# A change to a kernel

A Trainium2 kernel in raw Bass. Each change is traced through the code before it is run; then its result is given, and at the end why.

## The inputs

From the reference program:

~~~python
D_MODEL = 1024
BATCH = 1
SEQ = 256
DEPTH = 2
N_MIXERS = 2
D_PLE = 256
D_FF = 2816
RMS_EPS = 1e-6
SSD_EXPAND = 2
SSD_D_INNER = SSD_EXPAND * D_MODEL
SSD_HEAD_DIM = 64
SSD_HEADS = SSD_D_INNER // SSD_HEAD_DIM
SSD_GROUPS = 8
SSD_D_STATE = 128
SSD_CONV = 5
SSD_CHUNK = 128
SSD_BC = SSD_GROUPS * SSD_D_STATE
SSD_CONV_DIM = SSD_D_INNER + 4 * SSD_BC
SSD_IN_DIM = SSD_D_INNER + SSD_CONV_DIM + 2 * SSD_HEADS
GRID_W = 64
NA_HEAD_DIM = 64
NA_HEADS = D_MODEL // NA_HEAD_DIM
NA_WIN_ROWS = 8
NA_WIN_COLS = 16
NA_QBLOCK_COLS = 16
NA_KBLOCK_COLS = NA_QBLOCK_COLS + NA_WIN_COLS
NA_RPB_ROWS = 2 * NA_WIN_ROWS - 1
NA_RPB_COLS = 2 * NA_WIN_COLS - 1
N_SSD_LAYERS = (DEPTH + 1) // 2
N_NA_LAYERS = DEPTH // 2
DEPTH_2 = 1
HEAD_DIM = 64
N_HEADS_SB = 8
N_HEADS_FOX = 8
N_HEADS_MOBA = 8
BRANCH_WIDTH = 8 * HEAD_DIM
N_BRANCH = 3
D_FF_2 = 4 * D_MODEL
Q_BLOCK = 128
MOBA_BLOCK = 256
MOBA_TOPK = 3
MOBA_Q_CHUNK = 32
NEG_INF = -1e30
FORGET_BIAS_INIT = 2.0
def setup_inputs(seed=0):
    out = dict(first_inputs(seed))
    for name, value in second_inputs(seed + 1).items():
        if name != "x":
            out[name + "_2"] = value
    return out
def setup_inputs(seed=0):
    import zlib
    import numpy as np
    out = dict(_drawn_inputs(seed))
    spreads = {}
    factors = {'ffn1_norm': 4.668,
     'ffn2_norm': 7.13,
     'ple_norm': 27.648,
     'ple_post_norm': 21.557,
     'ssd_d': 7.285,
     'ssd_norm': 4.05,
     'na_q_norm': 24.889,
     'na_k_norm': 28.426,
     'na_rpb': 64.0,
     'norm_mix_2': 7.272,
     'norm_mlp_2': 17.704,
     'norm_final_2': 7.432,
     'b_forget_2': 2.8}
    for name, (base, spread) in spreads.items():
        noise = np.random.default_rng([zlib.crc32(name.encode()), seed]).standard_normal(out[name].shape)
        drawn = base * np.exp(spread * noise) if base else spread * noise
        out[name] = __import__('jax').numpy.asarray(drawn.astype(out[name].dtype))
    for name, factor in factors.items():
        out[name] = (out[name] * factor).astype(out[name].dtype)
    return out
~~~

## The kernel

This version passes the check below. Parts that the changes do not touch are left out, as marked.

~~~python
# ... lines 1 to 3 stand in the diff
from concourse import mybir
F32 = mybir.dt.float32
F32R = mybir.dt.float32r
ALU = mybir.AluOpType
ACT = mybir.ActivationFunctionType
AX = mybir.AxisListType.X
P = 128
D = 1024
EPS = 1e-6
BIG = 1e30
# ... lines 14 to 20 stand in the diff
C_CM = C_REL + 384
C_NA = C_CM + 128
# ... lines 23 to 58 left out
GROUPS = {
    "t_sums": "cum cumT dtm fcum fgm", "t_scores": "nscore tscore", "t_turned": "npT tturn xT", "t_values": "values tval",
    "a_gates": "aexp dtabs dtexp dtln lnd ct fabs fexp fln", "a_exp": "nexp texp sexp", "a_turned": "pt s2",
    "a_softplus": "spabs spexp spln", "a_split": "oThi oShi mixhi m_hi pThi", "a_nonlinear": "relu ftmp sig psig",
    "v_gates": "fgT dtT zs dt dta dtadd dtpos nml later fgadd lsg cq yms qgain pms", "v_max": "nmax tmax", "v_recip": "nrec trec",
# ... lines 64 to 70 stand in the diff
    def __init__(self, sems, known):
        self.sems, self.known = sems, known
        self.noted, self.count = {}, {}
    def sig(self, name, *key, by=1):
        sem = SEMAPHORE.get(name, name)
        self.count[sem] = self.count.get(sem, 0) + by
        self.noted[(name,) + key] = self.count[sem]
        return self.sems[sem], by
    def at(self, name, *key):
        return SEMAPHORE.get(name, name), self.known[(name,) + key] if self.known else 0
class Lane:
    def __init__(self, e, sems):
        self.e, self.sems, self.met, self.n, self.ready = e, sems, {}, 0, 0
    def wait_ge(self, name, value):
        if self.met.get(name, 0) < value:
            self.e.wait_ge(self.sems[name], value)
            self.met[name] = value
# ... lines 88 to 92 left out
class Names:
    def __init__(self, make):
        self.make, self.held = make, {}
    def __getitem__(self, name):
        if name not in self.held:
            self.held[name] = self.make(name)
        return self.held[name]
def f(x):
    return x.bitcast(F32)
def flat(x):
    return x.rearrange("p a b -> p (a b)")
def wsrc(w, k0, nk, c0, nc_):
# ... lines 105 to 118 stand in the diff
        for c in range(11):
            if extra is not None and c in (0, 2):
                p.add(("pproj", extra, c // 2), [wsrc(dr["ple_w_proj"][extra], 0, 2, c * 256, 512)], 2, 512)
# ... lines 122 to 138 stand in the diff
                p.add(("pgate", i, c, k), [wsrc(dr["ple_w_gate"][i], 4 * k, 4, c * 512, 512)], 4, 512)
    ffn(0, dr["ffn1_w_gu"][0], dr["ffn1_w_down"][0])
    w = dr["ssd_w_in"][0]
    p.add(("dt",), [wsrc(w, 0, 8, 8192, 64)], 8, 64)
    for label in SSD_TILES:
        if label[0] == "bc":
            base = 4096 + 2048 * label[2] + label[1] * P
            p.add(label, [wsrc(w, 0, 8, base, P), wsrc(w, 0, 8, base + 1024, P)], 8, 256)
# ... lines 147 to 176 left out
    for c in range(8):
        for k in range(2):
            p.add(("mup", c, k), [wsrc(dr["w_up_2"][0], 4 * k, 4, c * 512, 512)], 4, 512)
    for c in range(2):
        for y in range(8):
            p.add(("mdown", c, y), [wsrc(dr["w_down_2"][0], 4 * y, 4, c * 512, 512)], 4, 512)
    return p
SSD_TILES = [label for g in range(7) for label in (("z", g), ("x", g), ("bc", g, 0), ("bc", g, 1))]
# ... lines 185 to 191 stand in the diff
QUARTERS = ((0, 0), (0, 1), (1, 0), (1, 1))
QK_COL = (0, 1536, 3080)
GCOL = [PR_N, PR_N + 8, PR_N + 16, PR_N + 24, PR_N + 32, PR_N + 40, PR_N + 48, PR_N + 56, PR_MIX2, PR_MLP2]
def part(label, t, c, nco=2):
    return ("w_rel",) + label if t == 1 and c == nco - 1 else ("part",) + label + (t, c)
class Rot:
    def __init__(self, *ids):
        self.ids, self.i, self.held = ids, 0, set()
    def take(self):
        while True:
            b = self.ids[self.i % len(self.ids)]
            self.i += 1
            if b not in self.held:
                self.held.add(b)
                return b
# ... lines 207 to 213 left out
    for what, x in uses:
# ... lines 215 to 249 left out
    for what, m in three_steps():
# ... lines 251 to 268 left out
        elif what in ("logs", "sums"):
# ... lines 270 to 273 left out
def half(label, t):
    return (("w_rel",) if t else ("half",)) + label
def pair(c):
# ... lines 277 to 286 left out
def programs(dr, mem, banks, plan, ev):
    sig, at = ev.sig, ev.at
# ... lines 289 to 294 left out
    ss, ms, rs = st[:, 0:4], st[:, 4:6], st[:, 6:8]
    tile = plan.index
# ... lines 297 to 318 stand in the diff
        return st[:, 33 + 2 * (r % 2) + t:34 + 2 * (r % 2) + t]
    rsb = hwb[:, 0:256]
# ... lines 321 to 336 left out
    def named(label):
        return ("w_rel",) + label
# ... lines 339 to 356 left out
    def slot(label, j):
# ... lines 358 to 360 left out
    def block(label, j):
        return 2 * label[1] + j if label[0] == "x" else 16 + 16 * label[2] + 8 * j + label[1]
# ... lines 363 to 377 left out
    def itself(g, t):
        F0, B1, _, _ = weights(g)
# ... lines 380 to 382 left out
    def across(g, d):
        F0, B1, _, _ = weights(g)
        return B1[:, :, 0:P] if d else F0[:, :, P:256]
    def before_weights(g):
        if g == len(PREP) + 1:
            return ("w_rel",) + SSD_TILES[-1]
# ... lines 389 to 392 left out
    def sync(S):
        e = S.e
# ... lines 395 to 412 stand in the diff
                S.wait_ge(*at("y", 7))
            e.dma_start(mem["pT"][:, :, :], dr["pT"][i]).then_inc(*sig("d_pt", i, by=16))
# ... lines 415 to 421 stand in the diff
        def begin(n, i):
            ks = OPENING[n][i]
            k, z = ks[0], ks[-1] + 1
            slot = wview("raw", n)
            for c, src in enumerate(plan.tiles[n][0]):
                e.dma_start(slot[:, k:z, 256 * c:256 * c + 256], src[:, k:z, :]).then_inc(*sig(f"d_k{n}{i}", by=16))
        def residual(t, c):
            e.dma_start(h[:, t, chunk(c)], xsrc[:, t, chunk(c)]).then_inc(*sig(f"d_x{t}{c}", by=16))
# ... lines 430 to 432 left out
        residual(0, 1)
        residual(1, 1)
# ... lines 435 to 441 stand in the diff
                table()
# ... lines 443 to 445 left out
        for t in range(2):
            for c in range(2):
                S.wait_ge(*at("out", t, c))
                e.dma_start(outd[:, t, chunk(c)], xn[:, t, chunk(c)]).then_inc(*sig("d_out", t, c, by=16))
        S.wait_ge(*at("d_out", 1, 1))
        e.nop()
    def tensor(T):
# ... lines 453 to 461 left out
        def take(*label):
            n = T.n
            T.n += 1
            if tile[label] != n:
                raise ValueError(label)
            T.wait_ge(*at("w_hi", n))
            T.wait_ge(*at("w_lo", n))
            return wview("whi", n), wview("wlo", n)
        def featmajor(out, hi, lo, j, rhi, rlo, nk=8):
            for k in range(nk):
                mm(out, hi[:, k, j:j + P], rhi[:, k, :], k == 0, False)
                mm(out, hi[:, k, j:j + P], rlo[:, k, :], False, False)
                last = mm(out, lo[:, k, j:j + P], rhi[:, k, :], False, k == nk - 1)
            return last
        def tokmajor(outs, hi, lo, xhi, xlo, k0, nk, first, final, xw=None):
            for k in range(nk):
                for t in range(2):
# ... lines 479 to 489 left out
                    for o, z in cols:
                        last = mm(o, xl, hi[:, k, z], False, final and k == nk - 1)
# ... lines 492 to 501 left out
        def token_block(la, lb, bs, xhi, xlo, xw=None, between=None):
# ... lines 503 to 506 left out
        def token_half(x, label, bs, xhi, xlo, xw=None):
# ... lines 508 to 510 left out
            for t in range(2):
                for k in range(4):
# ... lines 513 to 520 left out
                    last = mm(banks[bs[t]], xl, hi[:, k, :], False, kk == 7)
                if x or t:
                    last.then_inc(*sig(*(half(label, t) if x else named(label))))
        def first_block(r, la, lb, bs, late=True):
            clear(*bs)
            for x, label in enumerate((la, lb)):
                hi, lo = take(*label)
                for t in range(2):
# ... lines 529 to 533 left out
                    for k in range(4):
                        T.wait_ge(*at("hTlo", r, t, 4 * x + k))
                        last = mm(banks[bs[t]], hTlo[:, 4 * x + k, t * P:(t + 1) * P], hi[:, k, :], False, 4 * x + k == 7)
# ... lines 537 to 540 left out
        def opening_block(la, lb, bs):
# ... lines 542 to 547 left out
            for x, label in enumerate((la, lb)):
# ... lines 549 to 553 left out
                for k in range(4):
# ... lines 555 to 557 left out
                    for t in range(2):
# ... lines 559 to 565 left out
                        last = mm(banks[bs[t]], xh, lo[:, k, :], False, 4 * x + k == 7)
                        if k == 3 and (t or x):
                            last.then_inc(*sig(*(half(label, t) if x else named(label))))
        def closing_block(labels, bs, xhi, xlo, first):
            held, k0 = [], first
            for label in labels:
                hi, lo = take(*label)
                held.append((label, hi, lo, k0))
                k0 += hi.shape[1]
            for t in range(2):
                for i, (label, hi, lo, kk) in enumerate(held):
                    nk = hi.shape[1]
                    for k in range(nk):
                        xh, xl = (y[:, kk + k, t * P:(t + 1) * P] for y in (xhi, xlo))
                        mm(banks[bs[t]], xh, hi[:, k, :], kk + k == 0, False)
                        mm(banks[bs[t]], xh, lo[:, k, :], False, False)
                        last = mm(banks[bs[t]], xl, hi[:, k, :], False, kk + k + 1 == k0)
                    if t:
                        last.then_inc(*sig(*named(label)))
                    elif i == len(held) - 1:
                        last.then_inc(*sig(*half(label, 0)))
# ... lines 587 to 590 left out
        def down(name, xhi, xlo, tiles, r, turn_last):
# ... lines 592 to 603 left out
        def ffn(i, r, extra=None):
            fa, aThi, aTlo = mem["fa"], mem["aThi"], mem["aTlo"]
# ... lines 606 to 627 left out
        def mixed_down(i, r, turn_last):
            aThi, aTlo, dThi = mem["aThi"], mem["aTlo"], mem["dThi"]
            tok = (slice(0, P), slice(P, 256))
            def block_of(k, t):
                return aThi[:, k, tok[t]], aTlo[:, k, tok[t]]
            def difference(j, x):
                return dThi[:, j, x, :], dTlo(j)[:, x, :]
            def three_products(b, stationary, hi, lo, start, stop):
                xh, xl = stationary
# ... lines 637 to 696 stand in the diff
            def turn_a(c):
# ... lines 698 to 714 left out
        def ple_first(i, c, between=None):
# ... lines 716 to 720 left out
            for t in range(2):
                for k in range(2):
# ... lines 723 to 725 left out
                    last = mm(banks[6 + t], xl, hi[:, k, :], False, k == 1)
# ... lines 727 to 753 left out
        def raw_tiles():
# ... lines 755 to 761 left out
            def raw(name, k):
# ... lines 763 to 808 left out
            def sums():
                o = banks[6]
                clear(6)
                T.wait_ge(*at("d_c2"))
                T.wait_ge(*at("dta"))
                ones = one.to_broadcast([P, P])
                mm(o[:, 0:32], U, dta[:, 0, 0:32], True, True)
                mm(o[:, 32:64], LO, dta[:, 0, 32:64], True, False)
                mm(o[:, 32:64], ones, dta[:, 1, 32:64], False, True)
                mm(o[:, 64:96], U, dta[:, 1, 0:32], True, False)
                mm(o[:, 64:96], ones, dta[:, 0, 0:32], False, True)
                mm(o[:, 96:128], LO, dta[:, 1, 32:64], True, True).then_inc(*sig("cum"))
                empties[6] = ("nml",)
                clear(7)
                for u, (t, d) in enumerate(UNITS):
                    done = mm(banks[7][0:32, u * P:u * P + P], dta[:, t, 32 * d:32 * d + 32], (U, LO)[d], True, t == d)
                    if t != d:
                        done = mm(banks[7][0:32, u * P:u * P + P], dta[:, 1 - t, 32 * d:32 * d + 32], ones, False, True)
                done.then_inc(*sig("cumT"))
                empties[7] = ("ct",)
# ... lines 829 to 1156 left out
            def sums():
                b = thbank["sums"]
                clear(b)
                T.wait_ge(*at("lsg"))
                mm(banks[b][:, 0:8], U, lsg[:, 0, :], True, True)
                mm(banks[b][:, 8:16], U, lsg[:, 1, :], True, False)
                mm(banks[b][:, 8:16], one.to_broadcast([P, P]), lsg[:, 0, :], False, True).then_inc(*sig("fcum"))
                empties[b] = ("cq",)
# ... lines 1165 to 1280 left out
    def scalar(A):
# ... lines 1282 to 1284 left out
        def copy(out, in_, **kw):
            return e.activation(out, in_, ACT.Identity, **kw)
        def ahead(m):
# ... lines 1288 to 1297 stand in the diff
            n = A.n
            A.n += 1
            if tile[label] != n:
                raise ValueError(label)
            ahead(n + NSPL - hold)
# ... lines 1303 to 1329 left out
        def down(name, tiles, r):
# ... lines 1331 to 1339 left out
        def ffn(i, r, extra=None):
            fa, aThi = mem["fa"], mem["aThi"]
# ... lines 1342 to 1348 stand in the diff
                    A.wait_ge(*at("dsum", i, c - 2))
                copy(mem["araw"][:, c % 2, :], b).then_inc(*sig("araw", i, c))
                copy(aThi[:, 2 * c, 0:P], b[:, 0:P])
                copy(aThi[:, 2 * c + 1, :], b[:, 256:512]).then_inc(*sig("aThi", i, c))
            def high_d(c):
                A.wait_ge(*at("dsum", i, c))
                d = mem["dsum"][:, c % 2, :]
# ... lines 1356 to 1378 stand in the diff
                else:
                    late_quarters(r)
            for c in range(11):
# ... lines 1382 to 1384 left out
                take("up", i, c, 0)
# ... lines 1386 to 1389 left out
                take("up", i, c, 1)
                for t in range(2):
                    A.wait_ge(*at(*half(("up", i, c, 1), t)))
                    A.wait_ge(*at("rs", r, t))
# ... lines 1394 to 1400 stand in the diff
            def high_a(c):
                for t in range(2):
                    A.wait_ge(*at("turn_m", c, t))
                    copy(mem["mThi"][:, 4 * c:4 * c + 4, t * P:(t + 1) * P], split4(banks[4 + t])).then_inc(*sig("mThi", c, t))
            for c in range(8):
# ... lines 1406 to 1409 left out
                for t in range(2):
                    A.wait_ge(*at(*half(("mup", c, 1), t)))
# ... lines 1412 to 1414 left out
                    act(mem["fm"][:, t, :], banks[pair(c)[t]], ACT.Relu, scale=rstd(9, t)).then_inc(*sig("relu", c, t))
            for _ in down(("mdown",), 8, 10):
                high_a(7)
        def ple_load(i):
            A.wait_ge(*at("d_pt", i))
            copy(mem["pThi"][:, :, :], mem["pT"][:, :, :]).then_inc(*sig("pThi", i))
# ... lines 1421 to 1446 left out
        def ssd():
# ... lines 1448 to 1463 left out
            def fetch(n):
                src = bass.AP(dr["cum"].tensor, dr["cum"].offset + (n % 2 * 64 + n // 2 * 4) * P, [[0, P], [32 * P, 2], [1, 4 * P]])
# ... lines 1466 to 1468 left out
                elif n >= 2:
                    last = n - (2 if n < HALVES else 3)
# ... lines 1471 to 1671 left out
        def three():
# ... lines 1673 to 1749 left out
            mix = mem["mix"]
# ... lines 1751 to 1795 left out
        e.dma_start(rows[:, 64:128], dr["ssd_a_log"].rearrange("a b c -> a (b c)").partition_broadcast(P)).then_inc(*sig("d_r", 1, by=16))
        e.dma_start(rows[:, 160:168], dr["b_forget_2"].partition_broadcast(P)).then_inc(*sig("d_r", 3, by=16))
# ... lines 1798 to 1807 left out
        e.dma_start(mem["row"][:, :], dr["norm_final_2"].rearrange("(a d) -> a d", a=1).partition_broadcast(P)).then_inc(*sig("d_row", 2, by=16))
        mlp()
    def vector(V):
        e = V.e
        def tt(out, a, b, op):
            return e.tensor_tensor(out, a, b, op)
        def stt(out, a, s, b, op0, op1):
            return e.scalar_tensor_tensor(out, a, s, b, op0, op1)
        def ahead(m):
            while V.ready < min(m, len(plan.tiles)):
# ... lines 1818 to 1824 stand in the diff
            V.n += 1
            if tile[label] != n:
                raise ValueError(label)
            ahead(n + NSPL - hold)
# ... lines 1829 to 1831 left out
        def low(r, t, c):
            V.wait_ge(*at("hThi", r, t, 4 * c + 3))
            for i in range(4):
                k = 4 * c + i
                hi, lo = (x[:, k, t * P:(t + 1) * P] for x in turned_into(r))
                stt(lo, banks[turn_bank(r, t, c)][:, i * P:(i + 1) * P], prm[:, GCOL[r] + k:GCOL[r] + k + 1], f(hi), ALU.mult, ALU.subtract).then_inc(*sig("hTlo", r, t, k))
# ... lines 1838 to 1845 left out
        def residual(r, t, c, event, b, scalar):
            V.wait_ge(*at(*event))
            stt(h[:, t, chunk(c)], banks[b], scalar, h[:, t, chunk(c)], ALU.mult, ALU.add).then_inc(*sig("h", r, t, c))
# ... lines 1849 to 1852 left out
        def down(name, tiles, r, scalars):
# ... lines 1854 to 1862 left out
            for t in range(2):
                residual(r, t, 1, half(name + (1, tiles - 1), t), ACC[1][t], scalars[t])
                mean_square(10, t)
            take(*name, 1, tiles - 1)
        def ffn(i, r, extra=None):
            fa, aThi, aTlo = mem["fa"], mem["aThi"], mem["aTlo"]
# ... lines 1869 to 1875 stand in the diff
                tt(aTlo[:, 2 * c + 1, :], b[:, 256:512], f(aThi[:, 2 * c + 1, :]), ALU.subtract).then_inc(*sig("aTlo", i, c))
            def low_d(c):
                V.wait_ge(*at("dThi", i, c))
                d = mem["dsum"][:, c % 2, :]
                tt(aTlo[:, 2 * c, P:256], d[:, 0:P], f(aThi[:, 2 * c, P:256]), ALU.subtract)
                tt(flat(dTlo(c)), d[:, P:512], f(flat(mem["dThi"][:, c, :, :])), ALU.subtract).then_inc(*sig("dTlo", i, c))
            def merged():
# ... lines 1883 to 1889 stand in the diff
                stt(wm, banks[5], 0.5, um, ALU.mult, ALU.add).then_inc(*sig("wm", i))
                stt(h[:, 1, chunk(1)], banks[4], 0.5, h[:, 1, chunk(1)], ALU.mult, ALU.add).then_inc(*sig("h22p", i))
# ... lines 1892 to 1920 stand in the diff
                    scaled(1)
                else:
                    late_quarters(r)
            for c in range(11):
# ... lines 1925 to 1932 left out
                take("up", i, c, 1)
                for t in range(2):
                    V.wait_ge(*at("ftmp", i, c, t))
# ... lines 1936 to 1942 stand in the diff
            def low_a(c):
                for t in range(2):
                    V.wait_ge(*at("mThi", c, t))
                    dst = (slice(None), slice(4 * c, 4 * c + 4), slice(t * P, (t + 1) * P))
                    tt(mem["mTlo"][dst], split4(banks[4 + t]), f(mem["mThi"][dst]), ALU.subtract).then_inc(*sig("mTlo", c, t))
# ... lines 1948 to 1958 left out
        def ple_load(i):
            V.wait_ge(*at("pThi", i))
            tt(mem["pTlo"][:, :, :], mem["pT"][:, :, :], f(mem["pThi"][:, :, :]), ALU.subtract).then_inc(*sig("pTlo", i))
# ... lines 1962 to 2324 left out
                    e.tensor_copy(cq[:, :, :], split3(banks[thbank["sums"]][:, 0:16])).then_inc(*sig("cq"))
# ... lines 2326 to 2390 left out
    def gpsimd(G):
        e = G.e
        def tt(out, a, b, op):
            return e.tensor_tensor(out, a, b, op)
# ... lines 2395 to 2413 left out
        def natt():
            def roots(i):
                c6 = NA_CHUNKS[i]
                which, c = c6 // 2, c6 % 2
                for t in range(2):
                    slot = 2 * which + t
# ... lines 2420 to 2446 left out
        def three():
            for what, n in three_steps():
                if what == "keep" and n in (3, 7):
                    br = n // 4
                    G.wait_ge(*at("oShi", br))
                    tt(flat(mem["oS"][:, 2 * br + 1, :, :]), flat(mem["oT"][:, br * 4:br * 4 + 4, :]), f(flat(mem["oS"][:, 2 * br, :, :])),
                       ALU.subtract).then_inc(*sig("oSlo_p", br))
        def differences(i, c):
            a, d = mem["araw"][:, c % 2, :], mem["dsum"][:, c % 2, :]
            pairs = lambda x: x.rearrange("p (x c) -> p x c", x=2)
            outer = bass.AP(a.tensor, a.offset, [list(list(a.ap)[0]), [384, 2], [1, P]])
            G.wait_ge(*at("araw", i, c))
            if c >= 2:
                G.wait_ge(*at("dTlo", i, c - 2))
            tt(pairs(d[:, 0:256]), a[:, P:256].unsqueeze(1).to_broadcast([P, 2, P]), outer, ALU.subtract).then_inc(*sig("dpair", i, c))
            G.wait_ge(*at("dpair", i, c))
# ... lines 2463 to 2499 stand in the diff
        rstds(3)
# ... lines 2501 to 2511 left out
    return dict(S=sync, T=tensor, A=scalar, V=vector, G=gpsimd)
def layout(nc):
    at = [16512]
    mem = {}
    def put(name, shape, dt=F32, offset=None):
        size = int(np.prod(shape[1:])) * 4
        o = at[0] if offset is None else offset
        mem[name] = nc.alloc_sbuf_tensor_at(name, list(shape), dt, offset=o)
        if offset is None:
            at[0] += (size + 63) // 64 * 64
        return o + (size + 63) // 64 * 64
# ... lines 2523 to 2529 left out
    hT0 = at[0]
    put("hThi", [P, 8, 256], F32R)
    put("hTlo", [P, 8, 256], F32R)
    a0 = at[0]
# ... lines 2534 to 2545 left out
    phase(("aThi", [P, 22, 256], F32R), ("aTlo", [P, 22, 256], F32R), ("ftmp", [P, 2, 256]), ("fa", [P, 2, 256]), ("pp", [P, 2, D]),
# ... lines 2547 to 2558 stand in the diff
    put("fm", [P, 2, 512], F32, z + 72 * 1024)
# ... lines 2560 to 2586 left out
def build(nc, dr):
    mem = layout(nc)
    with ExitStack() as ctx:
        banks = [ctx.enter_context(nc.psum_tensor(f"bank{i}", [P, 512], F32))[:, :] for i in range(8)]
        sems = Names(lambda name: ctx.enter_context(nc.semaphore("s_" + name)))
        plan = plan_of(dr)
# ... lines 2593 to 2598 left out
        block = ctx.enter_context(nc.Block())
        @block.sync
        def _(e):
            engines["S"](Lane(e, sems))
        @block.scalar
        def _(e):
            engines["A"](Lane(e, sems))
        @block.vector
        def _(e):
            engines["V"](Lane(e, sems))
        @block.gpsimd
        def _(e):
            engines["G"](Lane(e, sems))
        @block.tensor
        def _(e):
# ... lines 2614 to 2621 left out
def kernel(**inputs):
# ... lines 2623 to 2631 left out
    prm.append(columns(np.repeat(a["ssd_d"][0], 64)))
# ... lines 2633 to 2637 left out
    dr, ins = {}, {}
# ... lines 2639 to 2644 stand in the diff
    r = run_bass_kernel_spmd(nc, [ins], core_ids=[0])
    return r.results[0]["out_0"]
~~~

## The check

Each version is built for the chip and then run in the instruction-level simulator with its race detector on. The run must end, and the outputs must be finite and agree with the reference within bounds. A version can fail by a data race, a semaphore race, a deadlock, NaN or inf, wrong values, a read of memory that it has not written, or a refusal by the build. The simulator fills memory that was never written with NaN and refuses most reads of bytes that still belong to an earlier tile. The race detector takes semaphore waits and drains, with what follows from them, as order. Queue order serves between TensorE's matmuls and transposes, except in the row-tile case below; on another engine it does not order a compute instruction's write after an earlier compute instruction's read, whatever the distance. It also counts as data races, when nothing orders them, two engines on one PSUM bank and 32-partition quadrant, reads included; two matmuls from different row tiles of one tiling mode into one bank and quadrant; and two Pool instructions in which different Q7 cores both read or both write the same 16 partitions, the cores being counted from each operand's start partition. A wait on an engine's compute instruction covers its earlier compute instructions. Most reads of SBUF or PSUM bytes last written under another tensor's name are refused, padding included.

## Change 1, to the kernel above

~~~diff
--- before.py
+++ after.py
@@ -1,3 +1,4 @@
+import itertools
 from contextlib import ExitStack
 import numpy as np
 import concourse.bass as bass
@@ -14,7 +15,8 @@
 TOP = 3e38
 NRAW, NSPL = 4, 3
 TILE = 2048
-PAIRS = 7
+PAIRS = (3, 7, 7, 7)
+MIX = [(i, j) for i in range(4) for j in range(PAIRS[i])]
 C_ID, C_HALF = 0, 128
 C_U, C_LO, C_SU, C_SL, C_NLO = (130 + 128 * i for i in range(5))
 C_REL = 770
@@ -64,7 +66,7 @@
     "v_weights": "nnorm tfin", "v_logits": "tadd", "v_split": "oSlo oTlo mixlo m_lo pTlo", "v_qstat": "qss qms",
     "v_mix": "lifted mixed", "g_rstd": "rs prs qrs yrs", "t_products": "cbf cbb", "t_outputs": "y yrow", "v_weigh": "wmul wsum least",
     "a_weigh": "exps", "v_outputs": "yev yg yTlo", "a_outputs": "yThi ysq", "g_differences": "dpair droot dsum",
-    "g_sums": "tfirst tsecond tsum", "g_merged": "h12 h22", "v_merged": "h11 um wm h21 h22p h12p",
+    "g_merged": "h12 h22", "v_merged": "h11 um wm h21 h22p h12p",
 }
 SEMAPHORE = {name: group for group, names in GROUPS.items() for name in names.split()}
 class Events:
@@ -105,14 +107,11 @@
     return w[k0 * P:(k0 + nk) * P, c0:c0 + nc_].rearrange("(k p) c -> p k c", p=P)
 class Plan:
     def __init__(self):
-        self.tiles, self.index, self.raws, self.raw_of = [], {}, [], {}
+        self.tiles, self.index = [], {}
     def add(self, label, pieces, a, b):
         n = len(self.tiles)
         self.index[label] = n
         self.tiles.append((pieces, a, b))
-        if pieces:
-            self.raw_of[n] = len(self.raws)
-            self.raws.append(n)
 def plan_of(dr):
     p = Plan()
     def ffn(i, up, down, extra=None):
@@ -122,17 +121,17 @@
             for k in range(2):
                 p.add(("up", i, c, k), [wsrc(up, 4 * k, 4, x * 2816 + c * 256, 256) for x in range(2)], 4, 512)
         def rest(c, y):
-            k0, nk = REST[c, y]
+            k0, nk = down_tiles(PAIRS[i])[1][c, y]
             p.add(("down", i, c, y), [wsrc(down, k0, nk, c * 512, 512)], nk, 512)
-        rest(0, 0)
-        for j in range(PAIRS):
-            p.add(("paired", i, j), [wsrc(down, 2 * j, 2, 512, 512), wsrc(down, 2 * j, 2, 0, 512)], 2, 1024)
-            p.add(("mixed", i, j), None, 4, 512)
-            if j == 1:
-                rest(1, 0)
-        rest(0, 1)
-        rest(1, 1)
-        rest(1, 2)
+        order, tiles, last = down_tiles(PAIRS[i])
+        for what, x in order:
+            if what == "rest":
+                rest(*x)
+            else:
+                p.add(("paired", i, x), [wsrc(down, 2 * x, 2, 0, 512), wsrc(down, 2 * x + 1, 1, 512, 512)], 3, 512)
+                p.add(("mixed", i, x), [dr["mix"][i, x]], 4, 512)
+        for x in last:
+            rest(*x)
     def ple(i):
         for c in range(2):
             for k in range(2):
@@ -185,7 +184,25 @@
 SSD_TILES += [("x", 7), ("bc", 7, 0), ("bc", 7, 1), ("z", 7)]
 OPENING = (((0,), (1,), (2, 3)), ((0, 1), (2, 3)))
 PREP = (8, 16, 24)
-REST = {(0, 0): (14, 4), (0, 1): (18, 4), (1, 0): (14, 2), (1, 1): (16, 4), (1, 2): (20, 2)}
+BEATS = ((1, 2, 3, 4, 5, 6, 7), (1, 3, 5, 7), (1, 4, 7), (0, 1, 2, 3, 4))
+SSD_BEATS = (1, 25, 3)
+def down_tiles(pairs):
+    tiles, middle, last = {}, ([], []), [(0, 18, 22), (1, 16, 20), (1, 20, 22)]
+    for c, end in ((0, 18), (1, 16)):
+        for k in range(2 * pairs, end, 4):
+            middle[c].append((c, len(middle[c])))
+            tiles[middle[c][-1]] = (k, min(4, end - k))
+    closing = []
+    for c, k, end in last:
+        closing.append((c, sum(x[0] == c for x in tiles)))
+        tiles[closing[-1]] = (k, end - k)
+    others = [x for pair in itertools.zip_longest(middle[1], middle[0][1:]) for x in pair if x]
+    order = [("rest", middle[0][0])]
+    for j in range(pairs):
+        order.append(("pair", j))
+        if others:
+            order.append(("rest", others.pop(0)))
+    return order + [("rest", x) for x in others], tiles, closing
 HALVES = 2 * len(PREP) + 2
 NA_CHUNKS = (0, 2, 4, 1, 3, 5)
 NA_OUT = ((0, 0), (1, 0), (0, 1), (1, 1))
@@ -297,22 +314,12 @@
     nabank, thbank = na_banks(), three_banks()
     def wview(name, n):
         _, a, b = plan.tiles[n]
-        slot = plan.raw_of[n] % NRAW if name == "raw" else n % NSPL
-        return mem[name][:, slot, 0:a * b].rearrange("p (a b) -> p a b", a=a)
+        slots = NRAW if name == "raw" else NSPL
+        return mem[name][:, n % slots, 0:a * b].rearrange("p (a b) -> p a b", a=a)
     labels = list(plan.index)
-    def columns_of_tile(n):
+    def wflat(name, n, slots):
         _, a, b = plan.tiles[n]
-        return slice(512 if labels[n][0] == "paired" else 0, a * b)
-    def wsplit(name, n):
-        return mem[name][:, n % NSPL, columns_of_tile(n)]
-    def wsource(n):
-        if labels[n][0] == "mixed":
-            return mem[f"ts{labels[n][2] % 3}"][:, :]
-        return mem["raw"][:, plan.raw_of[n] % NRAW, columns_of_tile(n)]
-    def landed(n):
-        if labels[n][0] == "mixed":
-            return at("tsum", *labels[n][1:])
-        return at(f"d_w{plan.raw_of[n] % NRAW}", n)
+        return mem[name][:, n % slots, 0:a * b]
     def dTlo(c):
         return mem["dTloA"][:, c, :, :] if c < 5 else mem["dTloB"][:, c - 5, :, :]
     def rstd(r, t):
@@ -395,18 +402,21 @@
         xsrc = dr["x"].rearrange("a (t p) d -> p (a t) d", p=P)
         def load(n):
             pieces, a, b = plan.tiles[n]
-            q, slot = plan.raw_of[n], wview("raw", n)
-            if q >= NRAW:
-                m = plan.raws[q - NRAW]
-                last = (m,) if m > 1 else (m, 3)
+            slot = wview("raw", n)
+            if n >= NRAW:
+                last = (n - NRAW,) if n - NRAW > 1 else (n - NRAW, 3)
                 S.wait_ge(*at("w_hi", *last))
                 S.wait_ge(*at("w_lo", *last))
-                if labels[m][0] == "paired":
-                    S.wait_ge(*at("tsum", *labels[m][1:]))
+            if labels[n][0] == "paired":
+                e.dma_start(slot[:, 0:2, :], pieces[0]).then_inc(*sig(f"d_w{n % NRAW}", n, by=16))
+                e.dma_start(slot[:, 2:3, :], pieces[1]).then_inc(*sig(f"d_w{n % NRAW}", n, by=16))
+                return
+            if labels[n][0] == "mixed":
+                S.wait_ge(*at("m_last", *labels[n][1:]))
             c = 0
             for src in pieces:
                 wd = src.shape[2]
-                e.dma_start(slot[:, :, c:c + wd], src).then_inc(*sig(f"d_w{q % NRAW}", n, by=16))
+                e.dma_start(slot[:, :, c:c + wd], src).then_inc(*sig(f"d_w{n % NRAW}", n, by=16))
                 c += wd
         def pos(i):
             if i == 0:
@@ -415,7 +425,7 @@
             e.dma_start(mem["row"][:, :], dr["ple_post_norm"][i:i + 1, :].partition_broadcast(P)).then_inc(*sig("d_row", i, by=16))
         def table():
             rp = dr["rpb"]
-            S.wait_ge(*at("w_rel", "mixed", 2, PAIRS - 1))
+            S.wait_ge(*at("w_rel", "mixed", 2, PAIRS[2] - 1))
             for y in range(2):
                 src = bass.AP(rp.tensor, 464 - 249 - 15 - (4 - y) * 31, [[1, 64], [465, 16], [1, 250]])
                 e.dma_start(mem["tb"][64 * y:64 * y + 64, :, 0:250], src).then_inc(*sig("d_tb", y, by=16))
@@ -435,7 +445,7 @@
         begin(1, 0)
         begin(1, 1)
         e.dma_start(cst[:, 130:NCST], dr["cst"][:, 130:NCST]).then_inc(*sig("d_c2", by=16))
-        for n in plan.raws[2:]:
+        for n in range(2, len(plan.tiles)):
             if n == tile["yout", 7] + 5:
                 pos(0)
             if n == tile["qkv", NA_CHUNKS[1], 0]:
@@ -637,60 +647,64 @@
                 mm(banks[b], xh, hi, start, False)
                 mm(banks[b], xh, lo, False, False)
                 return mm(banks[b], xl, hi, False, stop)
-            def rest(c, y, bs, starts):
-                k0, nk = REST[c, y]
+            order, tiles, last = down_tiles(PAIRS[i])
+            def rest(c, y):
+                k0, nk = tiles[c, y]
+                bs = (2, 3) if c else (6, 7)
+                starts = (not c and y == 0, y == 0)
                 label = ("down", i, c, y)
                 hi, lo = take(*label)
                 T.wait_ge(*at("aTlo", i, (k0 + nk - 1) // 2))
                 for k in range(nk):
                     for t in range(2):
-                        last = three_products(bs[t], block_of(k0 + k, t), hi[:, k, :], lo[:, k, :], starts[t] and k == 0, False)
-                last.then_inc(*sig(*named(label)))
+                        done = three_products(bs[t], block_of(k0 + k, t), hi[:, k, :], lo[:, k, :], starts[t] and k == 0, False)
+                done.then_inc(*sig(*named(label)))
             def seven(j):
-                first, final = j == 0, j == PAIRS - 1
+                first, final = j == 0, j == PAIRS[i] - 1
                 hi, lo = take("paired", i, j)
                 T.wait_ge(*at("aTlo", i, j))
                 T.wait_ge(*at("dTlo", i, j))
-                three_products(0, block_of(2 * j, 0), hi[:, 0, 512:1024], lo[:, 0, 512:1024], first, final)
-                three_products(2, difference(j, 2), hi[:, 1, 0:512], lo[:, 1, 0:512], first, False)
-                three_products(6, block_of(2 * j + 1, 0), hi[:, 1, 512:1024], lo[:, 1, 512:1024], False, False).then_inc(
+                three_products(0, block_of(2 * j, 0), hi[:, 0, :], lo[:, 0, :], first, final)
+                three_products(2, difference(j, 2), hi[:, 2, :], lo[:, 2, :], first, False)
+                three_products(6, block_of(2 * j + 1, 0), hi[:, 1, :], lo[:, 1, :], False, False).then_inc(
                     *sig("w_rel", "paired", i, j))
                 hi, lo = take("mixed", i, j)
                 if first:
                     clear(4)
                 three_products(4, difference(j, 0), hi[:, 0, :], lo[:, 0, :], first, final)
-                three_products(5, block_of(2 * j, 1), hi[:, 1, :], lo[:, 1, :], first, final)
-                three_products(1, difference(j, 1), hi[:, 2, :], lo[:, 2, :], first, final)
-                three_products(7, block_of(2 * j + 1, 1), hi[:, 3, :], lo[:, 3, :], False, False).then_inc(*sig("w_rel", "mixed", i, j))
+                three_products(5, block_of(2 * j, 1), hi[:, 3, :], lo[:, 3, :], first, final)
+                three_products(1, difference(j, 1), hi[:, 1, :], lo[:, 1, :], first, final)
+                three_products(7, block_of(2 * j + 1, 1), hi[:, 2, :], lo[:, 2, :], False, False).then_inc(*sig("w_rel", "mixed", i, j))
             clear(6, 7)
-            rest(0, 0, (6, 7), (True, True))
+            rest(0, 0)
             turn_last()
             clear(0, 1, 2, 3, 5)
-            for j in range(PAIRS):
-                seven(j)
-                if j == 1:
-                    rest(1, 0, (2, 3), (False, True))
+            for what, x in order[1:]:
+                if what == "rest":
+                    rest(*x)
+                else:
+                    seven(x)
             for b, event in ((0, "um"), (1, "um"), (4, "h12p"), (5, "wm")):
                 empties[b] = (event, i)
-            closing_block([("down", i, 0, 1)], (6, 7), aThi, aTlo, REST[0, 1][0])
+            closing_block([("down", i) + last[0]], (6, 7), aThi, aTlo, tiles[last[0]][0])
             residual_in(r, 0, (6, 7))
-            held, k0 = [], REST[1, 1][0]
-            for y in (1, 2):
-                hi, lo = take("down", i, 1, y)
-                held += [(hi[:, k, :], lo[:, k, :], y) for k in range(REST[1, y][1])]
+            held, k0 = [], tiles[last[1]][0]
+            for x in last[1:]:
+                hi, lo = take("down", i, *x)
+                held += [(hi[:, k, :], lo[:, k, :]) for k in range(tiles[x][1])]
             T.wait_ge(*at("aTlo", i, 10))
             for t in range(2):
-                for k, (hi, lo, y) in enumerate(held):
-                    last = three_products(2 + t, block_of(k0 + k, t), hi, lo, False, k == len(held) - 1)
+                for k, (hi, lo) in enumerate(held):
+                    done = three_products(2 + t, block_of(k0 + k, t), hi, lo, False, k == len(held) - 1)
                     if t == 0 and k == 2:
                         turn(r, 0, 0)
                     if t == 0 and k == 3:
                         turn(r, 1, 0)
                     if t and r == 1 and k == 1:
                         turn(1, 0, 1)
-                    if t and k == REST[1, 1][1] - 1:
-                        last.then_inc(*sig(*named(("down", i, 1, 1))))
-                last.then_inc(*sig(*half(("down", i, 1, 2), t)))
+                    if t and k == tiles[last[1]][1] - 1:
+                        done.then_inc(*sig(*named(("down", i) + last[1])))
+                done.then_inc(*sig(*half(("down", i) + last[2], t)))
             residual_in(r, 1, (2, 3))
         def mlp():
             fa, aThi, aTlo = mem["fm"], mem["mThi"], mem["mTlo"]
@@ -1288,10 +1302,10 @@
             while A.ready < min(m, len(plan.tiles)):
                 n = A.ready
                 A.ready += 1
-                A.wait_ge(*landed(n))
+                A.wait_ge(*at(f"d_w{n % NRAW}", n))
                 if n >= NSPL:
                     A.wait_ge(*at(*named(labels[n - NSPL])))
-                copy(wsplit("whi", n), wsource(n)).then_inc(*sig("w_hi", n))
+                copy(wflat("whi", n, NSPL), wflat("raw", n, NRAW)).then_inc(*sig("w_hi", n))
         split4 = lambda x: x.rearrange("p (a b) -> p a b", a=4)
         split2 = lambda x: x.rearrange("p (a b) -> p a b", a=2)
         def take(*label, hold=0):
@@ -1342,7 +1356,7 @@
             def high_a(c):
                 A.wait_ge(*at("turn_a", i, c))
                 b = banks[4 + c % 2]
-                if c >= PAIRS:
+                if c >= PAIRS[i]:
                     copy(flat(aThi[:, 2 * c:2 * c + 2, :]), b).then_inc(*sig("aThi", i, c))
                     return
                 if c >= 2:
@@ -1356,23 +1370,25 @@
                 copy(aThi[:, 2 * c, P:256], d[:, 0:P])
                 copy(flat(mem["dThi"][:, c, :, :]), d[:, P:512]).then_inc(*sig("dThi", i, c))
             def mixed_down(r):
+                order, _, last = down_tiles(PAIRS[i])
                 take("down", i, 0, 0)
                 high_a(10)
-                for j in range(PAIRS):
-                    take("paired", i, j)
-                    take("mixed", i, j)
-                    if j == 1:
-                        take("down", i, 1, 0)
-                A.wait_ge(*at("w_rel", "paired", i, PAIRS - 1))
+                for what, x in order[1:]:
+                    if what == "rest":
+                        take("down", i, *x)
+                        continue
+                    take("paired", i, x)
+                    take("mixed", i, x)
+                A.wait_ge(*at("w_rel", "paired", i, PAIRS[i] - 1))
                 copy(flat(mem["ftmp"][:, :, :]), banks[0], scale=0.5).then_inc(*sig("root", i))
-                take("down", i, 0, 1)
-                take("down", i, 1, 1)
+                take("down", i, *last[0])
+                take("down", i, *last[1])
                 early_quarters(r)
                 early_squares(r)
                 if r == 1:
                     square(1, 0, 1)
                     high(1, 0, 1)
-                take("down", i, 1, 2)
+                take("down", i, *last[2])
                 if r == 1:
                     square(1, 1, 1)
                     high(1, 1, 1)
@@ -1394,7 +1410,7 @@
                     if c:
                         A.wait_ge(*at("fa", i, c - 1, t))
                     act(mem["ftmp"][:, t, :], bank_half(pair(c)[t], 0), ACT.Silu, scale=rstd(r, t)).then_inc(*sig("ftmp", i, c, t))
-                if 1 <= c <= PAIRS:
+                if 1 <= c <= PAIRS[i]:
                     high_d(c - 1)
             mixed_down(r + 1)
         def mlp():
@@ -1818,7 +1834,7 @@
                 n = V.ready
                 V.ready += 1
                 V.wait_ge(*at("w_hi", n))
-                tt(wsplit("wlo", n), wsource(n), f(wsplit("whi", n)), ALU.subtract).then_inc(*sig("w_lo", n))
+                tt(wflat("wlo", n, NSPL), wflat("raw", n, NRAW), f(wflat("whi", n, NSPL)), ALU.subtract).then_inc(*sig("w_lo", n))
         split4 = lambda x: x.rearrange("p (a b) -> p a b", a=4)
         def take(*label, hold=0):
             n = V.n
@@ -1869,7 +1885,7 @@
             def low_a(c):
                 V.wait_ge(*at("aThi", i, c))
                 b = banks[4 + c % 2]
-                if c >= PAIRS:
+                if c >= PAIRS[i]:
                     tt(flat(aTlo[:, 2 * c:2 * c + 2, :]), b, f(flat(aThi[:, 2 * c:2 * c + 2, :])), ALU.subtract).then_inc(*sig("aTlo", i, c))
                     return
                 tt(aTlo[:, 2 * c, 0:P], b[:, 0:P], f(aThi[:, 2 * c, 0:P]), ALU.subtract)
@@ -1883,7 +1899,7 @@
                 um, wm = flat(mem["ftmp"][:, :, :]), flat(fa[:, :, :])
                 V.wait_ge(*at("root", i))
                 stt(h[:, 0, chunk(0)], banks[0], 0.5, h[:, 0, chunk(0)], ALU.mult, ALU.add).then_inc(*sig("h11", i))
-                V.wait_ge(*at("w_rel", "mixed", i, PAIRS - 1))
+                V.wait_ge(*at("w_rel", "mixed", i, PAIRS[i] - 1))
                 stt(um, banks[1], 0.5, um, ALU.mult, ALU.subtract).then_inc(*sig("um", i))
                 stt(h[:, 0, chunk(1)], banks[4], 0.5, h[:, 0, chunk(1)], ALU.mult, ALU.add).then_inc(*sig("h12p", i))
                 V.wait_ge(*at("um", i))
@@ -1892,29 +1908,31 @@
                 V.wait_ge(*at("wm", i))
                 tt(h[:, 1, chunk(0)], h[:, 1, chunk(0)], wm, ALU.subtract).then_inc(*sig("h21", i))
             def mixed_down(r):
+                order, _, last = down_tiles(PAIRS[i])
                 take("down", i, 0, 0)
                 low_a(10)
-                for j in range(PAIRS):
-                    take("paired", i, j)
-                    take("mixed", i, j)
-                    if j == 1:
-                        take("down", i, 1, 0)
+                for what, x in order[1:]:
+                    if what == "rest":
+                        take("down", i, *x)
+                        continue
+                    take("paired", i, x)
+                    take("mixed", i, x)
+                take("down", i, *last[0])
                 merged()
-                take("down", i, 0, 1)
                 V.wait_ge(*at("h21", i))
                 for t in range(2):
-                    residual(r, t, 0, half(("down", i, 0, 1), t), 6 + t, 0.5)
-                take("down", i, 1, 1)
+                    residual(r, t, 0, half(("down", i) + last[0], t), 6 + t, 0.5)
+                take("down", i, *last[1])
                 early_quarters(r)
                 V.wait_ge(*at("h22", i))
                 for t in range(2):
-                    residual(r, t, 1, half(("down", i, 1, 2), t), 2 + t, 0.5)
+                    residual(r, t, 1, half(("down", i) + last[2], t), 2 + t, 0.5)
                     if r == 1 and t == 0:
                         low(1, 0, 1)
                         mean_square(1, 0)
                 if r == 1:
                     scaled(0)
-                take("down", i, 1, 2)
+                take("down", i, *last[2])
                 if r == 1:
                     mean_square(1, 1)
                     low(1, 1, 1)
@@ -1936,7 +1954,7 @@
                     if c:
                         V.wait_ge(*at("turn_a", i, c - 1))
                     stt(fa[:, t, :], bank_half(pair(c)[t], 1), rstd(r, t), mem["ftmp"][:, t, :], ALU.mult, ALU.mult).then_inc(*sig("fa", i, c, t))
-                if 1 <= c <= PAIRS:
+                if 1 <= c <= PAIRS[i]:
                     low_d(c - 1)
             mixed_down(r + 1)
         def mlp():
@@ -2463,37 +2481,51 @@
             tt(d[:, 256:384], a[:, 384:512], d[:, 0:P], ALU.subtract).then_inc(*sig("droot", i, c))
             G.wait_ge(*at("droot", i, c))
             tt(d[:, 384:512], a[:, 256:384], d[:, 256:384], ALU.subtract).then_inc(*sig("dsum", i, c))
-        def sums(i, j):
-            n = tile["paired", i, j]
-            w, o = mem["raw"][:, plan.raw_of[n] % NRAW, :], mem[f"ts{j % 3}"][:, :]
-            halves = lambda x: x.rearrange("p (x c) -> p x c", x=2)
-            G.wait_ge(*landed(n))
-            if j >= 3:
-                G.wait_ge(*at("w_lo", tile["mixed", i, j - 3]))
-            elif j:
-                G.wait_ge(*at("w_rel", "up", i, 10, 1))
-            else:
-                G.wait_ge(*at("dTlo", i, PAIRS - 1))
-            tt(halves(o[:, 0:1024]), halves(w[:, 512:1536]), w[:, 0:512].unsqueeze(1).to_broadcast([P, 2, 512]), ALU.add).then_inc(*sig("tfirst", i, j))
-            G.wait_ge(*at("tfirst", i, j))
-            tt(o[:, 1024:1536], o[:, 0:512], w[:, 1024:1536], ALU.add).then_inc(*sig("tsecond", i, j))
-            G.wait_ge(*at("tsecond", i, j))
-            tt(o[:, 1536:2048], o[:, 1024:1536], w[:, 1536:2048], ALU.add).then_inc(*sig("tsum", i, j))
+        def block(i, j, c, k):
+            w = dr["ffn1_w_down" if i % 2 == 0 else "ffn2_w_down"][i // 2]
+            return w[256 * j + 128 * k:256 * j + 128 * k + 128, 512 * c:512 * c + 512].unsqueeze(1)
+        def ready(step, n):
+            if 0 <= n < len(MIX):
+                G.wait_ge(*at(step, *MIX[n]))
+        def mix(b):
+            ready("m_copy", b - 1)
+            ready("m_first", b - 2)
+            ready("m_second", b - 3)
+            if b < len(MIX):
+                i, j = MIX[b]
+                e.dma_start(dr["mix"][i, j], block(i, j, 1, 0).to_broadcast([P, 4, 512])).then_inc(*sig("m_copy", i, j, by=16))
+            if 0 <= b - 1 < len(MIX):
+                i, j = MIX[b - 1]
+                e.dma_start(dr["mix"][i, j, :, 0:3, :], block(i, j, 0, 0).to_broadcast([P, 3, 512]), accum_op=ALU.add).then_inc(*sig("m_first", i, j, by=16))
+            if 0 <= b - 2 < len(MIX):
+                i, j = MIX[b - 2]
+                e.dma_start(dr["mix"][i, j, :, 1:4, :], block(i, j, 1, 1).to_broadcast([P, 3, 512]), accum_op=ALU.add).then_inc(*sig("m_second", i, j, by=16))
+            if 0 <= b - 3 < len(MIX):
+                i, j = MIX[b - 3]
+                e.dma_start(dr["mix"][i, j, :, 2:3, :], block(i, j, 0, 1), accum_op=ALU.add).then_inc(*sig("m_last", i, j, by=16))
+        def mix_at(n):
+            G.wait_ge(*at("w_hi", n))
+            mix(next(beats))
         def ffn(i, extra=None):
-            for c in range(PAIRS):
-                differences(i, c)
+            n = tile["up", i, 0, 0]
+            for c in range(11):
+                if c < PAIRS[i]:
+                    differences(i, c)
                 if c == 2 and extra is not None:
                     ple_rstd(extra)
-            for j in range(PAIRS):
-                sums(i, j)
+                if c in BEATS[i]:
+                    mix_at(tile["up", i, c, 0])
             G.wait_ge(*at("h12p", i))
             tt(h[:, 0, chunk(1)], h[:, 0, chunk(1)], flat(mem["ftmp"][:, :, :]), ALU.add).then_inc(*sig("h12", i))
             G.wait_ge(*at("wm", i))
             G.wait_ge(*at("h22p", i))
             tt(h[:, 1, chunk(1)], h[:, 1, chunk(1)], flat(mem["fa"][:, :, :]), ALU.add).then_inc(*sig("h22", i))
+        beats = iter(range(len(MIX) + 3))
         rstds(0)
         ffn(0)
         rstds(1)
+        for k in range(*SSD_BEATS):
+            mix_at(tile[SSD_TILES[k]])
         ssd()
         rstds(2)
         ffn(1, 0)
@@ -2547,12 +2579,9 @@
           ("sg", [P, 2, D]), ("xn", [P, 2, D]), ("pT", [P, 2, 256]), ("pThi", [P, 2, 256], F32R), ("pTlo", [P, 2, 256], F32R))
     put("araw", [P, 2, 512], F32, z + 64 * 1024)
     put("dsum", [P, 2, 512], F32, z + 68 * 1024)
-    put("ts0", [P, TILE], F32, z + 64 * 1024)
-    put("ts1", [P, TILE], F32, hT0)
-    put("ts2", [P, TILE], F32, hT0 + 8 * 1024)
-    put("dThi", [P, PAIRS, 3, P], F32R, a0)
+    put("dThi", [P, 7, 3, P], F32R, a0)
     put("dTloA", [P, 5, 3, P], F32R, z + 56 * 1024)
-    put("dTloB", [P, PAIRS - 5, 3, P], F32R, z + 72 * 1024)
+    put("dTloB", [P, 2, 3, P], F32R, z + 72 * 1024)
     put("rThi", [P, 8, 256], F32R, z + 48 * 1024)
     put("rTlo", [P, 8, 256], F32R, z + 56 * 1024)
     phase(("mThi", [P, 32, 256], F32R), ("mTlo", [P, 32, 256], F32R))
@@ -2639,6 +2668,7 @@
     for name, v in arrays.items():
         ins["in_" + name] = v
         dr[name] = nc.dram_tensor("in_" + name, v.shape, F32, kind="ExternalInput").ap()
+    dr["mix"] = nc.dram_tensor("mix", (4, 7, P, 4, 512), F32, kind="Internal").ap()
     dr["cum"] = nc.dram_tensor("cum", (4, 32, P), F32, kind="Internal").ap()
     dr["out"] = nc.dram_tensor("out_0", (1, 256, D), F32, kind="ExternalOutput").ap()
     build(nc, dr)
~~~

### Trace

1. The hunks, in diff order.
   - `PAIRS` becomes (3, 7, 7, 7), and `MIX` lists 24 (i, j) pairs.
   - `g_sums` goes. `raws` and `raw_of` go, so every tile uses raw slot n % 4.
   - `down_tiles` replaces `REST`. Paired tiles become 3x512; mixed tiles stay 4x512, now loaded from DRAM `mix`.
   - `wflat` replaces the column slices.
   - Sync waits on `m_last`; the `tsum` wait goes.
   - Tensor: new weight indices and a new order of rests.
   - Scalar and vector: the same order; `merged()` moves after a take.
   - Pool: `sums` is replaced by copy and accumulate DMAs with `m_copy`, `m_first`, `m_second`, `m_last`, paced by `BEATS` and `SSD_BEATS`.
   - Layout: `ts0` to `ts2` go. A new internal DRAM tensor `mix` appears.

2. Tiling. `down_tiles(7)` gives middle (0,0)=(14,4) and (1,0)=(14,2), then closing (0,1)=(18,4), (1,1)=(16,4), (1,2)=(20,2). These equal the old `REST`. `down_tiles(3)` gives c=0: (6,4), (10,4), (14,4), then 18 to 22; c=1: (6,4), (10,4), (14,2), then (16,4), (20,2). Its order is rest(0,0), pair 0, (1,0), pair 1, (0,1), pair 2, (1,1), (0,2), (1,2). Pairs cover k=0..5, so all 22 blocks appear once per column half.

3. PSUM flags. `starts = (not c and y == 0, y == 0)`. Banks 6 and 7 start only in rest(0,0). Bank 2 starts in pair 0 through `difference(j, 2)`, and bank 3 starts in rest(1,0). In ffn 0, rest(0,1) has starts (False, False) and keeps adding. The stops are on the closing tiles. Nothing is restarted here.

4. Algebra. Name the blocks B11, B21 (column half 0) and B12, B22 (half 1). The copy fills slots 0..3 with `block(i, j, 1, 0)` = B12. The first accumulate adds B11 to slots 0..2, the second adds B22 to slots 1..3, the last adds B21 to slot 2. The result is B11+B12, B11+B12+B22, all four, B12+B22. The old `sums` order was B11+B12, B22+B12, B11+B12+B22, all. The new matmuls read hi 0, 3, 1, 2 for those same four operands. Paired holds B11, B21, B22 and is read as 0, 2, 1 for banks 0, 2, 6. The values agree.

5. Data order inside one mix tensor. `mix(b)` waits for `m_copy` b-1, `m_first` b-2, `m_second` b-3, then issues first(b-1), second(b-2), last(b-3). Could an accumulate meet an earlier write still in flight? The Trainium skill's page "DMA: Bandwidth & Descriptors" says an accumulate must wait for the earlier DMA's semaphore. Each stage does wait for the prior stage of the same tensor. Broadcast is only on the source, so no destination element is named twice. GpSimd is also the required issuer for accumulate. This part is ordered.

6. Count of beats. 7 + 8 + 4 + 3 + 5 = 27, which is 24 + 3. So `next(beats)` never runs out and last(23) goes out at b=26. Deadlines: ffn 0 needs last(0..2), at b=3..5, c=4..6. ffn 1 needs 3..9, done by b=12 in the SSD beats (7..14). ffn 2 needs 10..16, the final one at b=19 on its c=1. ffn 3 needs 17..23, at b=20..26, by its c=4. Each is issued before its mixed tile. No cycle shows in the printed lines; Pool's `ssd` body is left out.

7. Raw slots. Mixed (0,0) is tile 24 (22 up tiles, down 22, paired 23). Its load waits for `w_hi` and `w_lo` of tile 20, then `m_last`. With no Pool reader of raw any more, dropping the `tsum` wait leaves no reader unguarded. The two paired DMAs add 32 to `d_w`, and `at` gives the total after both.

8. Differences with `PAIRS[0]` = 3. `high_d` and `low_d` run at c=1..3, differences at c=0..2. For c>=3 the full 512 columns go straight from the bank to `aThi` and `aTlo`. Each `dsum` is waited on by scalar before the next ffn's `araw`. The closing block's read of `aTlo` 10 is covered by vector order: `low_a(10)` precedes the `w_lo` produced at take("paired", 0). The new merged position waits on mixed w_rel, which tensor gives without needing merged, so it closes.

9. Semaphore values, one stage at a time. Is there one DMA in flight per semaphore? `m_copy`: `ready("m_copy", b - 1)` precedes copy b, yes. `m_first`: first(b-2) is awaited before first(b-1), yes. `m_second`: second(b-3) is awaited before second(b-2), yes. `m_last`: `mix(b)` issues last(b-3), and last(b-4) is awaited by nothing on Pool.

10. Run it by hand. At c=4 `mix(3)` issues last(0), +16. At c=5 `mix(4)` waits for `w_hi` of tile 10, copy(3), first(2), second(1), and issues last(1) on the same semaphore. Then c=6 issues last(2) and c=7 last(3). Sync's wait for (0,0) is `m_last >= 16` and comes only at tile 24, so it gives no earlier order. Could `w_hi` of tile 10 imply last(0)? It implies the load of raw tile 10, and no mixed tile has been loaded. Could second(1) imply it? It was issued before last(0) and is a separate DMA. Neither closes the question.

11. So the 16 that sync waits for can be made by last(1) instead of last(0), or by part of each. The same DMA page warns that two in-flight DMAs sharing a semaphore let a wait pass before the earlier has landed, and that DMAs through one engine or queue are not ordered at completion. The same pattern recurs for last(1) and last(2), and for later groups. Its data consequence would be a load of `mix[0, 0]` slot 2 while B21 is still being added.

12. Weighing. Values, flags, tile order, beats and slots agree. The open place is `m_last`: intermediate values are awaited while later increments are in flight and unordered. It is present on every schedule, first at sync's wait for (0,0), and is a semaphore fault before it is a data fault. The remaining doubt is whether the detector credits completion order to one Pool queue; the stated ordering rules give no such credit. The forecast is a semaphore race.

Verdict before the run: it fails with a semaphore race (chance of passing: 35 in 100).

### Result

The version failed with a semaphore race.

~~~text
SemaphoreRace: SP (I-226) waits for semaphore $211 s_m_last >= 16, which can be met by Pool (I-6525) (incremented it to 16) and also by Pool (I-6525) (incremented it to 16), Pool (I-6541) (incremented it to 48): on hardware the wait may pass after either.
~~~

## Trying a fix

Steps 9 to 11 found it: SP's `s_m_last >= 16` counts last(0), I-6525; I-6541, reaching 48, is the third increment, last(2), equally unordered against that wait. Pool must await last(b-4) before issuing last(b-3), which orders the whole chain.

~~~diff
--- before.py
+++ after.py
@@ -2492,4 +2492,5 @@
             ready("m_first", b - 2)
             ready("m_second", b - 3)
+            ready("m_last", b - 4)
             if b < len(MIX):
                 i, j = MIX[b]
~~~

Each increment of `m_last` now follows the full count of the previous one, so SP's wait can only be met by the increments it counts. `ready` skips indices outside 0 to 23, and last(b-4) went out one beat earlier, so the new wait adds no cycle. The other three stages already have this order. The remaining risk is a fault hidden behind the first, such as the beats placed before Pool's left-out `ssd` body, or a bound on values. Chance of passing: 85 in 100.

The patched version passed the check.

The run confirms that the line cures the race; the patched version was not run on a chip. It gives up the overlap of consecutive last accumulates. Standing before `if b < len(MIX):`, it also holds back that beat's other DMAs, a little more order than needed. "Pool must await last(b-4)" is too strong: separate semaphores for the DMAs in flight would also do. The feared fault around Pool's `ssd` did not show.

## Why change 1 failed

The Trainium skill's "DMA: Bandwidth & Descriptors" asks for one semaphore per DMA in flight, since a later one's increments can fill the count. Before the change, `tsum` was raised by Pool compute instructions, and a wait on one covers the earlier ones. By that page a chip could be harmed: sync could load `mix` for pair (0, 0) while slot 2 still lacks B21 (not run).

The trace in hindsight. The forecast of a semaphore race was right. Step 9 decided it by going through the four semaphores and finding that "last(b-4) is awaited by nothing on Pool". Step 10 ran the beats with real numbers and found no other order. Both hold. Step 11 singled out last(1), while the message shows a count of 48, which is last(2); the cause is the same. Step 6 left Pool's `ssd` body open, and step 8 leans on partly unprinted `take` lines; the patched version passed, so neither hid a fault that the check finds. The result settles step 12's doubt for this case: issue from Pool alone did not order the increment of last(1) after that of last(0).

To carry over. When a change issues a staggered series of DMAs that share one semaphore per stage, check for every stage, the final one included, each wait that uses an intermediate value: every increment it does not count must be ordered after that wait, or after the increments it counts. A wait on the issuing engine for the previous increment is one way to get this, and separate semaphores for the DMAs in flight avoid the question.
